# A change to a kernel

A Trainium2 kernel in Tile. Each change is traced through the code before it is run; then its result is given, and at the end why.

## The inputs

From the reference program:

~~~python
D_MODEL = 1024
BATCH = 1
SEQ = 1024
DEPTH = 1
DEC_BATCH = 8
DEC_SEQ = 16
PAST_LEN = 256
CHUNK = 64
D_SSM = 512
SSM_GROUP = 16
N_SSM_GROUPS = D_SSM // SSM_GROUP
SSM_STATE = 64
D_POOL = 256
POOL_WINDOWS = (2, 4, 8, 16)
N_POOL_GROUPS = len(POOL_WINDOWS)
POOL_GROUP = D_POOL // N_POOL_GROUPS
POOL_BUF = max(POOL_WINDOWS) - 1
N_MEM = 256
MEM_HEADS = 4
D_MEM = 256
MEM_HEAD_DIM = D_MEM // MEM_HEADS
D_MIX = D_SSM + D_POOL + D_MEM
N_BRANCH = 3
D_FF = 2816
CONV_W = 3
EPS = 1e-6
DT_MIN = 1e-3
DT_MAX = 1e-1
kernel_name = "hybrid_streaming_encoder_step"
F32 = jnp.float32
~~~

The reference program's inputs, by name, type and shape:

~~~text
x_prompt: float32 [1, 1024, 1024]
x_sample: float32 [8, 16, 1024]
mem_prompt: float32 [1, 256, 1024]
cache_mem_k: float32 [1, 8, 256, 4, 64]
cache_mem_v: float32 [1, 8, 256, 4, 64]
state_ssm_re: float32 [1, 8, 32, 64]
state_ssm_im: float32 [1, 8, 32, 64]
state_pool: float32 [1, 8, 15, 256]
state_conv: float32 [1, 8, 2, 2816]
g_pre1: float32 [1, 1024]
w_in: float32 [1, 1024, 1024]
ssm_lam_re: float32 [1, 32, 64]
ssm_lam_im: float32 [1, 32, 64]
ssm_log_dt: float32 [1, 32]
ssm_b_re: float32 [1, 32, 64, 16]
ssm_b_im: float32 [1, 32, 64, 16]
ssm_c_re: float32 [1, 32, 16, 64]
ssm_c_im: float32 [1, 32, 16, 64]
ssm_d: float32 [1, 512]
w_glu: float32 [1, 512, 512]
b_glu: float32 [1, 512]
w_pool: float32 [1, 4, 64, 64]
pool_scale: float32 [1, 256]
g_mem: float32 [1, 1024]
w_mem_k: float32 [1, 1024, 256]
w_mem_v: float32 [1, 1024, 256]
w_gate: float32 [1, 1024, 3072]
b_gate: float32 [1, 3072]
w_br_ssm: float32 [1, 512, 1024]
w_br_pool: float32 [1, 256, 1024]
w_br_mem: float32 [1, 256, 1024]
w_out: float32 [1, 1024, 1024]
g_post1: float32 [1, 1024]
g_pre2: float32 [1, 1024]
w_ffn_up: float32 [1, 1024, 5632]
w_dw: float32 [1, 3, 2816]
b_dw: float32 [1, 2816]
w_ffn_down: float32 [1, 2816, 1024]
g_post2: float32 [1, 1024]
~~~

## The kernel

This version passes the check below. Parts that the changes do not touch are left out, as marked.

~~~python
from contextlib import ExitStack
import concourse.bass as bass
import concourse.tile as tile
from concourse import mybir
from concourse.masks import make_identity
F32 = mybir.dt.float32
F32R = mybir.dt.float32r
I32 = mybir.dt.int32
AF = mybir.ActivationFunctionType
OP = mybir.AluOpType
AX = mybir.AxisListType
PSUM = bass.MemoryType.PSUM
DRAM = bass.MemoryType.DRAM
NT = 1152
NFF = 22
EPS = 1e-6
NSG = 6
V_GPRE1, V_GPRE2, V_GMEM, V_BGATE, V_BGLU = 0, 8, 16, 24, 48
V_PSCALE, V_D, V_WDW, V_BDW, V_GPOST1, V_GPOST2, V_N = 52, 54, 58, 124, 146, 154, 162
C_INV, C_INVW, C_E16, C_N = 0, 32, 34, 50
LOG2E = 1.4426950408889634
LN2_HI, LN2_LO = 0.693145751953125, 1.42860682030941723212e-6
INV2PI = 0.15915494309189535
PI2_1, PI2_2, PI2_3 = 6.28125, 1.93500518798828125e-3, 3.0199159819567e-7
RMAGIC = 12582912.0
class K:
    def __init__(self, tc, ctx, I, O, dbg=None):
        self.tc, self.nc, self.ctx, self.I, self.O = tc, tc.nc, ctx, I, O
        self.dbg = dbg or {}
        self.const = ctx.enter_context(tc.tile_pool(name="const", bufs=1))
        self.mp = ctx.enter_context(tc.tile_pool(name="m", bufs=9))
        self.raw = ctx.enter_context(tc.tile_pool(name="raw", bufs=3))
        self.w1 = ctx.enter_context(tc.tile_pool(name="w1", bufs=6))
        self.dram = ctx.enter_context(tc.tile_pool(name="dram", bufs=1, space=DRAM))
        self.ps = ctx.enter_context(tc.tile_pool(name="ps", bufs=4, space=PSUM))
    def pc(self):
        return self.ps.tile([128, 512], F32, tag="c", name="pc")
    def sm(self):
        return self.ps.tile([128, 512], F32, tag="s", name="ps")
    def mtile(self, shape, dt=F32, name="mt"):
        return self.mp.tile(shape, dt, tag="m", name=name)
    def rawtile(self, shape, name="rawt"):
        return self.raw.tile(shape, F32, tag="raw", name=name)
    def dump(self, name, ap):
        if name in self.dbg:
            self.nc.sync.dma_start(self.dbg[name], ap)
    def split(self, hi, lo, src, eng=None):
        nc = self.nc
        nc.scalar.activation(hi, src, AF.Copy)
        (eng or nc.vector).tensor_sub(lo, src, hi)
    def load_raw(self, src, shape=(128, 8, 128)):
        r = self.rawtile(list(shape))
        self.nc.sync.dma_start(r, src)
        return r
    def load_w(self, src, shape=(128, 8, 128), pool=None, tag="w", dst=None, r=None):
        pool = pool or self.w1
        if r is None:
            r = self.load_raw(src, shape)
        if dst is None:
            dst = [pool.tile(list(shape), F32R, tag=tag, name=n) for n in ("whi", "wlo")]
        self.split(dst[0], dst[1], r)
        return dst
    def rsqrt(self, pool, ss, n):
        nc = self.nc
        v = pool.tile([128, n], F32, tag="rs_v", name="rs_v", bufs=2)
        nc.vector.tensor_scalar(v, ss, 1.0 / 1024, EPS, op0=OP.mult, op1=OP.add)
        y = pool.tile([128, n], F32, tag="rs_y", name="rs_y", bufs=2)
        t = pool.tile([128, n], F32, tag="rs_t", name="rs_t", bufs=2)
# ... lines 69 to 76 left out
    def row_bcast(self, pool, rs, n, bank=None):
        nc = self.nc
        d = pool.tile([128, n, 128], F32, tag="tmp", name="diag")
        nc.vector.tensor_mul(d, self.ident[:, None, :].to_broadcast([128, n, 128]),
                             rs[:, :, None].to_broadcast([128, n, 128]))
        b = (self.sm() if bank is None else bank)[:, 0:n * 128]
        nc.tensor.matmul(b, self.ones, d.rearrange("p t n -> p (t n)"), start=True, stop=True)
        return b
    def mm3(self, out, whi, wlo, xhi, xlo, start, stop):
        nc = self.nc
        nc.tensor.matmul(out, whi, xhi, start=start, stop=False)
        nc.tensor.matmul(out, whi, xlo, start=False, stop=False)
        nc.tensor.matmul(out, wlo, xhi, start=False, stop=stop)
    def consts(self):
        nc, c = self.nc, self.const
        self.vec = c.tile([128, V_N], F32, name="vec")
        nc.scalar.dma_start(self.vec, self.I["vec"])
        self.cst = c.tile([128, C_N], F32, name="cst")
        nc.scalar.dma_start(self.cst, self.I["cst"])
        self.ident = c.tile([128, 128], F32, name="ident")
        make_identity(nc, self.ident)
        self.ones = c.tile([128, 128], F32, name="ones")
        nc.gpsimd.memset(self.ones, 1.0)
    def feat_split(self, x, hi, lo, col, ks):
        nc = self.nc
        for k in ks:
            g = self.vec[:, col + k:col + k + 1]
            nc.scalar.activation(hi[:, k, :], x[:, k, :], AF.Copy, scale=g)
            nc.vector.scalar_tensor_tensor(lo[:, k, :], x[:, k, :], g, hi[:, k, :], op0=OP.mult, op1=OP.subtract)
    def feat_rms(self, P, x, n, engs):
        nc = self.nc
        ss = self.sm()[:, 0:n]
        for a in range(4):
            sq = P.tile([128, 2, n * 128], F32, tag="sq", name="sq")
            xa = x[:, 2 * a:2 * a + 2]
            if engs[a] is nc.scalar:
                nc.scalar.activation(sq, xa, AF.Square)
            else:
                engs[a].tensor_mul(sq, xa, xa)
            for k in range(2):
                for t in range(n):
                    nc.tensor.matmul(ss[:, t:t + 1], sq[:, k, t * 128:t * 128 + 128], self.ones[:, 0:1],
                                     start=(a, k, t) == (0, 0, 0), stop=(a, k, t) == (3, 1, n - 1))
        return self.rsqrt(P, ss, n)
    def h_load(self, c):
        x = self.mtile([128, 8, 384], F32, "xT")
        for a in range(4):
            self.nc.sync.dma_start(x[:, 2 * a:2 * a + 2], self.I["xT"][c][:, 2 * a:2 * a + 2])
        return x
    def h_split(self, x):
        hi = self.mtile([128, 8, 384], F32R, "hhi")
        lo = self.mtile([128, 8, 384], F32R, "hlo")
        self.hhi.append(hi)
        self.hlo.append(lo)
        self.feat_split(x, hi, lo, V_GPRE1, range(8))
    def h_rms(self, P, c, x, engs):
        rs = self.feat_rms(P, x, 3, engs)
        self.nc.scalar.activation(self.rb[:, c, :], self.row_bcast(P, rs, 3), AF.Copy)
    def proj(self, w, c, nk, xhi, xlo, wk=0, bank=None):
        whi, wlo = w
        b = (self.pc() if bank is None else bank)[:, 0:384]
        for kt in range(nk):
            self.mm3(b, whi[:, wk + kt, :], wlo[:, wk + kt, :], xhi(kt, c), xlo(kt, c), kt == 0, kt == nk - 1)
        return b
    def hx(self):
        return (lambda kt, c: self.hhi[c][:, kt, :]), (lambda kt, c: self.hlo[c][:, kt, :])
    @staticmethod
    def ch(c):
        return slice(c * 384, c * 384 + 384)
    def z_tile(self, w, c):
        return self.proj(w, c, 8, *self.hx())
    def scaled(self, P, c, b):
        sg = P.tile([128, 384], F32, tag="sg", name="sg")
        self.nc.vector.tensor_mul(sg, b, self.rb[:, c, :])
        return sg
    @staticmethod
    def pieces(c):
        return (((0, 2, 0, 144, 0), (2, 1, 0, 96, 288)),
                ((2, 1, 96, 144, 0), (3, 2, 0, 144, 48), (5, 1, 0, 48, 336)),
                ((5, 1, 48, 144, 0), (6, 2, 0, 144, 96)))[c]
    def mem_load(self):
        x = self.mtile([128, 8, 256], F32, "mem")
        for a in range(2):
            self.nc.sync.dma_start(x[:, 4 * a:4 * a + 4], self.I["memT"][:, 4 * a:4 * a + 4])
        return x
    def mem_prep(self, P, x):
        nc = self.nc
        mhi = self.mtile([128, 8, 256], F32R, "mhi")
        mlo = self.mtile([128, 8, 256], F32R, "mlo")
        self.feat_split(x, mhi, mlo, V_GMEM, range(8))
        rs = self.feat_rms(P, x, 2, [nc.gpsimd] * 4)
        rsm = P.tile([128, 2], F32, tag="rsm", name="rsm")
        nc.vector.tensor_copy(rsm, rs)
        rbs = P.tile([128, 256], F32, tag="find", name="rbs")
        nc.scalar.activation(rbs, self.row_bcast(P, rsm, 2), AF.Copy)
        return mhi, mlo, rsm, rbs
    def mem_kv(self, P, mem, nm, ws):
        nc = self.nc
        mhi, mlo, rs, rbs = mem
        kvs = P.tile([128, 2, 256], F32, tag="tmp", name="kvs")
        kv = [self.sm()[:, 0:256] for _ in range(2)]
        for h in range(2):
            whi, wlo = ws[h]
            for o in range(2):
                sl = slice(o * 128, o * 128 + 128)
                for k in range(4):
                    kt = 4 * h + k
                    if nm == "mk":
                        self.mm3(kv[o], whi[:, k, sl], wlo[:, k, sl], mhi[:, kt, :], mlo[:, kt, :], kt == 0, kt == 7)
                    else:
                        self.mm3(kv[o], mhi[:, kt, sl], mlo[:, kt, sl], whi[:, k, :], wlo[:, k, :], kt == 0, kt == 7)
        for o in range(2):
            if nm == "mk":
                nc.vector.tensor_mul(kvs[:, o, :], kv[o], rbs)
            else:
                nc.scalar.activation(kvs[:, o, :], kv[o], AF.Copy, scale=rs[:, o:o + 1])
        nc.sync.dma_start(self.O[nm], kvs)
    def start(self, P, pair, done):
# ... lines 195 to 197 left out
        I = self.I
        V, G = nc.vector, nc.gpsimd
# ... lines 200 to 223 left out
    def ssm_params(self, P):
        nc = self.nc
        V = nc.vector
        self.pp = pp = P
        par = pp.tile([128, 3, 16], F32, name="par", tag="par")
# ... lines 229 to 231 left out
        def T(shape=(128, 16)):
            self.sm_n += 1
            return pp.tile(list(shape), F32, name=f"pr{self.sm_n}", tag=f"pr{self.sm_n}", bufs=1)
# ... lines 235 to 256 left out
        V.tensor_scalar(tn, th, INV2PI, RMAGIC, op0=OP.mult, op1=OP.add)
# ... lines 258 to 272 left out
        def cpow(dst, src, by):
            n = dst[1] - dst[0]
            d, s = slice(9 - dst[1], 9 - dst[0]), slice(9 - src[1], 9 - src[0])
            by = 8 - by
            br = PW[:, 0, by:by + 1, :].to_broadcast([128, n, 16])
            bi = PW[:, 1, by:by + 1, :].to_broadcast([128, n, 16])
            V.tensor_mul(t1[:, :n], PW[:, 0, s], br)
            V.tensor_mul(t2[:, :n], PW[:, 1, s], bi)
            V.tensor_sub(PW[:, 0, d], t1[:, :n], t2[:, :n])
            V.tensor_mul(t1[:, :n], PW[:, 0, s], bi)
            V.tensor_mul(t2[:, :n], PW[:, 1, s], br)
            V.tensor_add(PW[:, 1, d], t1[:, :n], t2[:, :n])
# ... lines 285 to 306 left out
        self.bc = bc = P.tile([128, 4, 16, 16], F32, tag="bc", name="bc")
        nc.sync.dma_start(bc, self.I["bc"])
        tm = P.tile([128, 576], F32, tag="tg", name="tm")[:, :512].rearrange("p (i b c) -> p i b c", i=2, b=16)
        G = nc.gpsimd
# ... lines 311 to 320 left out
        self.h0 = P.tile([128, 2, 16, 8], F32, tag="h0", name="h0")
        nc.sync.dma_start(self.h0, self.I["st"])
        self.fin = P.tile([128, 2, 16], F32, tag="fin", name="fin")
        self.find = P.tile([128, 2, 16, 8], F32, tag="find", name="find")
# ... lines 325 to 327 left out
    def ssm_table(self, P, q):
        V = self.nc.vector
        bq = slice(4 * q, 4 * q + 4)
        W = self.ar[2][:, 1024 * (q % 2):1024 * (q % 2) + 1024].rearrange("p (i b k) -> p i b k", i=2, b=4)
        for i in range(2):
            V.tensor_copy(W[:, i, :, 0], self.w8[i][:, bq])
        L = 1
        while L < 128:
            br = W[:, 0, :, L - 1:L].to_broadcast([128, 4, L])
            bi = W[:, 1, :, L - 1:L].to_broadcast([128, 4, L])
            a = P.tile([128, 256], F32, tag="tw", name="wa")[:, :4 * L].rearrange("p (b k) -> p b k", b=4)
            b = P.tile([128, 256], F32, tag="tw", name="wb")[:, :4 * L].rearrange("p (b k) -> p b k", b=4)
# ... lines 340 to 348 left out
    def ssm_prep(self, P, q):
        nc = self.nc
        G, V = nc.gpsimd, nc.vector
        bq = slice(4 * q, 4 * q + 4)
        PW = self.PW
        def pw(i, t0, n):
            return PW[:, i, t0:t0 + n, bq].rearrange("p t b -> p b t")[:, :, :, None].to_broadcast([128, 4, n, 16])
        def cf(a, n):
            return a[:, bq, None, :].to_broadcast([128, 4, n, 16])
        br, bi = cf(self.bb[:, 0], 8), cf(self.bb[:, 1], 8)
        BA = self.ar[2][:, 2048:3072].rearrange("p (i b t c) -> p i b t c", i=2, b=4, t=8)
        tm = P.tile([128, 576], F32, tag="tg", name="tg")[:, :512].rearrange("p (b t c) -> p b t c", b=4, t=8)
# ... lines 361 to 367 left out
        CA = P.tile([128, 2, 4, 9, 16], F32, tag="CA", name="CA")
        tm = P.tile([128, 576], F32, tag="tg", name="tg").rearrange("p (b t c) -> p b t c", b=4, t=9)
# ... lines 370 to 376 left out
        BAT = ar[:, 0:1024].rearrange("p (b i n) -> p b i n", b=4, i=2)
        for hb in range(2):
            pt = self.sm().rearrange("p (b i n) -> p b i n", b=2, i=2)
            for b in range(2):
                for i in range(2):
                    nc.tensor.transpose(pt[:, b, i, :], BA[:, i, 2 * hb + b].rearrange("p t c -> p (t c)"), self.ident)
            nc.scalar.activation(BAT[:, 2 * hb:2 * hb + 2], pt, AF.Copy)
        Cs = ar[:, 1024:2048].rearrange("p (b g n) -> p b g n", b=4, g=2)
# ... lines 385 to 390 left out
        for g in range(2):
            h = slice(64 * g, 64 * g + 64)
            for b in range(4):
                G.tensor_copy(Bd[h, :, b, :, 2 * b + g], self.bb[h, :, 4 * q + b, :])
        gp = self.sm()[:, 0:128]
        for b in range(4):
            for i in range(2):
                nc.tensor.matmul(gp, Bd[:, i, b].rearrange("p c g -> p (c g)"),
                                 CA[:, i, b, 1:9, :].rearrange("p t c -> p (t c)"),
                                 start=(b, i) == (0, 0), stop=(b, i) == (3, 1))
        gs = P.tile([128, 128], F32, tag="gs", name="gs")
        nc.scalar.activation(gs, gp, AF.Copy)
        e16 = self.cst[:, C_E16:C_E16 + 16]
        V.scalar_tensor_tensor(gs[:, 112:128], e16, self.vec[:, V_D + q:V_D + q + 1], gs[:, 112:128], op0=OP.mult, op1=OP.add)
        DG = self.DG[q]
        nc.sync.dma_start(DG[0:8].rearrange("s c (g d) -> (c g) s d", g=8), gs.rearrange("p (s c) -> p s c", s=8))
        Ts = P.tile([128, 8, 128], F32, tag="CA", name="Ts")
        nc.sync.dma_start(Ts, bass.AP(tensor=DG.tensor, offset=DG.offset, ap=[[128, 128], [2048, 8], [1, 128]]))
        Tq = ar[:, 2048:3072].rearrange("p (g n) -> p g n", g=8)
        nc.scalar.activation(Tq.rearrange("p g (o c) -> p g o c", o=8), Ts.rearrange("p o (g c) -> p g o c", g=8), AF.Copy)
        return BAT, Cs, Tq, self.ssm_table(P, q)
    def ssm_main(self, P, q, D, prep):
        nc = self.nc
        G, V = nc.gpsimd, nc.vector
        BAT, Cs, Tq, W = prep
        U = P.tile([128, 8, 144], F32, tag="U", name="U")
        nc.sync.dma_start(U, D.rearrange("j (c g) k -> (j c) g k", g=8))
        bq = slice(4 * q, 4 * q + 4)
        Sp = [self.sm().rearrange("p (b k) -> p b k", b=4) for _ in range(2)]
        Sd = self.sm()[:, 0:128].rearrange("p (i b k) -> p i b k", i=2, b=4)
        for i in range(2):
            for b in range(4):
                for g in range(2):
                    lt = BAT[:, b, i, 64 * g:64 * g + 64]
                    nc.tensor.matmul(Sp[i][64 * g:64 * g + 64, b, :], lt, U[:, 2 * b + g, 0:128],
                                     start=True, stop=True, tile_position=(0, 64 * g))
                    nc.tensor.matmul(Sd[64 * g:64 * g + 64, i, b, :], lt, U[:, 2 * b + g, 128:144],
                                     start=True, stop=True, tile_position=(0, 64 * g))
        Wr, Wi = W[:, 0], W[:, 1]
        def tmp(n=512, w=4):
            return P.tile([128, 576], F32, tag="tmp", name="tmp")[:, :n].rearrange("p (b k) -> p b k", b=w)
        Vt = P.tile([128, 2, 4, 128], F32, tag="V", name="V")
        a = tmp()
        V.tensor_mul(a, Wr, Sp[0])
        V.tensor_mul(Vt[:, 0], Wi, Sp[1])
        V.tensor_add(Vt[:, 0], Vt[:, 0], a)
        b_ = tmp()
        V.tensor_mul(b_, Wi, Sp[0])
        V.tensor_mul(Vt[:, 1], Wr, Sp[1])
        V.tensor_sub(Vt[:, 1], Vt[:, 1], b_)
        R = tmp()
# ... lines 442 to 444 left out
        Y = Vt
# ... lines 446 to 448 left out
        Xs = P.tile([128, 4, 2, 144], F32, tag="Xs", name="Xs")
        G.memset(Xs[:, :, :, 0:1], 0.0)
        for i in range(2):
            m1, m2 = tmp(), tmp()
            (G if i else V).tensor_mul(m1, Wi if i else Wr, Y[:, 0])
            V.tensor_mul(m2, Wr if i else Wi, Y[:, 1])
            op = OP.add if i else OP.subtract
            for g in range(2):
                h = slice(64 * g, 64 * g + 64)
                V.tensor_tensor(Xs[64 * i:64 * i + 64, :, g, 1:128], m1[h, :, 0:127], m2[h, :, 0:127], op=op)
            V.tensor_tensor(self.fin[:, i, bq], m1[:, :, 127], m2[:, :, 127], op=op)
        A8 = [self.PW[:, i, 0, bq, None].to_broadcast([128, 4, 8]) for i in range(2)]
        Sdv = Sd.rearrange("p i b (s k) -> p i b s k", k=2)
        prev = self.h0[:, :, bq, :]
        sm = P.tile([128, 4, 4, 8], F32, tag="sd", name="sd")
# ... lines 464 to 466 left out
        for k in range(2):
            t1, t2 = sm[:, 0], sm[:, 1]
            cur = sm[:, 2:4] if k == 0 else self.find[:, :, bq, :]
            for i in range(2):
                V.tensor_mul(t1, A8[0], prev[:, i])
                V.tensor_mul(t2, A8[1], prev[:, 1 - i])
                V.tensor_tensor(t1, t1, t2, op=OP.add if i else OP.subtract)
                V.tensor_add(cur[:, i], t1, Sdv[:, i, :, :, k])
            prev = cur
# ... lines 476 to 479 left out
        Yo = P.tile([128, 8, 144], F32, tag="Yo", name="Yo")
        for s in range(3):
            n = min(3, 8 - 3 * s)
            yp = self.sm()
            for g in range(3 * s, 3 * s + n):
                o = yp[:, (g - 3 * s) * 144:(g - 3 * s + 1) * 144]
                nc.tensor.matmul(o, Tq[:, g, :], U[:, g, :], start=True, stop=False)
                nc.tensor.matmul(o, Cs[:, g // 2, g % 2, :], Xs[:, g // 2, g % 2, :], start=False, stop=True)
            nc.scalar.activation(Yo[:, 3 * s:3 * s + n, :], yp[:, 0:144 * n].rearrange("p (g k) -> p g k", k=144),
                                 AF.Gelu_apprx_tanh)
        DY = self.dram.tile([8, 16, 8, 144], F32, tag="DY", name="DY", bufs=4)
        nc.sync.dma_start(DY.rearrange("o c g k -> (o c) g k"), Yo)
        return DY
    def ssm_out(self, P):
        nc = self.nc
        nc.scalar.dma_start(self.O["ssm_p"], self.fin)
        nc.scalar.dma_start(self.O["ssm_s"], self.find)
    def pool_load(self, P, pb):
        nc = self.nc
        E = P.tile([128, 8, 162], F32, tag="U", name="E")
        nc.gpsimd.memset(E[:, :, 0:2], 0.0)
        sp = P.tile([128, 8, 8, 2], F32, tag="pst", name="pst")
        nc.sync.dma_start(sp, self.I["pst"][pb])
        D = self.Dz[4 + pb].rearrange("j p k -> p j k")
        nc.sync.dma_start(E[:, :, 2:130], D[:, :, 0:128])
        dz = P.tile([128, 8, 16], F32, tag="pst", name="dz")
# ... lines 506 to 512 left out
    def shift_add(self, out, x, s, rows=slice(0, 128)):
        V = self.nc.vector
        if s < 8:
            V.tensor_add(out[rows, s:8, :], x[rows, s:8, :], x[rows, 0:8 - s, :])
            V.tensor_add(out[rows, 0:s, 1:162], x[rows, 0:s, 1:162], x[rows, 8 - s:8, 0:161])
        else:
            V.tensor_add(out[rows, :, 1:162], x[rows, :, 1:162], x[rows, :, 0:161])
    def pool_branch(self, P, pb, E):
        nc = self.nc
        V, G = nc.vector, nc.gpsimd
        def grow(src, s, rows=slice(0, 128)):
            t = P.tile([128, 8, 162], F32, tag={2: "Xs", 4: "Yo"}.get(s, "U"), name=f"S{s}")
            G.memset(t[rows, :, 0:1], 0.0)
            self.shift_add(t, src, s, rows)
            return t
        diff = P.tile([128, 8, 144], F32, tag="Xs" if pb else "Yo", name="diff")
        def fin(S, rows):
            w = self.cst[rows, C_INVW + pb:C_INVW + pb + 1]
            tab = self.cst[rows, C_INV + 16 * pb:C_INV + 16 * pb + 16].rearrange("p (j k) -> p j k", j=8)
            V.tensor_mul(S[rows, :, 2:4], S[rows, :, 2:4], tab)
            V.tensor_sub(diff[rows, :, 0:2], S[rows, :, 2:4], E[rows, :, 2:4])
            V.scalar_tensor_tensor(diff[rows, :, 2:128], S[rows, :, 4:130], w, E[rows, :, 4:130], op0=OP.mult, op1=OP.subtract)
            for k in range(2):
                V.scalar_tensor_tensor(diff[rows, :, 128 + k:144:2], S[rows, :, 132 + k:162:4], w,
                                       E[rows, :, 132 + k:162:4], op0=OP.mult, op1=OP.subtract)
        lo, hi = slice(0, 64), slice(64, 128)
        if pb == 0:
            s2 = grow(E, 1)
            s4 = grow(s2, 2, hi)
            fin(s2, lo)
            fin(s4, hi)
        else:
            s2 = grow(E, 1)
            s4 = grow(s2, 2)
            s8 = grow(s4, 4)
            s16 = grow(s8, 8, hi)
            fin(s8, lo)
            fin(s16, hi)
        df = diff.rearrange("p j k -> p (j k)")
        self.dump(f"diff{pb}", df)
        wp = P.tile([128, 128], F32, tag="gs", name="wp")
        nc.sync.dma_start(wp, self.I["w_pool"][pb])
        for c in range(3):
            b = self.sm()[:, 0:384]
            nc.tensor.matmul(b, wp, df[:, self.ch(c)], start=True, stop=True)
            yp = P.tile([128, 384], F32, tag="tmp", name="ypool")
            nc.scalar.activation(yp, b, AF.Copy, scale=self.vec[:, V_PSCALE + pb:V_PSCALE + pb + 1])
            nc.sync.dma_start(self.Dpool[pb][:, self.ch(c)], yp)
    def attention_decode(self, P):
        nc = self.nc
        cq = P.tile([128, 768], F32, tag="CA", name="cq")
# ... lines 564 to 568 left out
        for hp in range(2):
            qd = qdt[:, hp].rearrange("p j (b k) -> p b j k", k=2)
            for e in range(2):
                es = slice(64 * e, 64 * e + 64)
                nc.gpsimd.tensor_copy(Qbd[es, hp, :, e, :].rearrange("p b (j k) -> p b j k", k=2), qd[es])
        sc = [self.sm().rearrange("p (h m) -> p h m", h=2) for _ in range(2)]
        for b in range(8):
            if b % 2 == 0:
                ck = P.tile([128, 2, 2, 256], F32, tag="U", name="ck")
                nc.sync.dma_start(ck, self.I["ck"][b // 2])
            r = 32 * (b % 4)
            for hp in range(2):
                nc.tensor.matmul(sc[b // 4][r:r + 32, hp, :], Qbd[:, hp, b].rearrange("p e s -> p (e s)"),
                                 ck[:, b % 2, hp, :], start=True, stop=True, tile_position=(0, r))
        yield
        mx = P.tile([128, 4], F32, tag="mxd", name="mx")
# ... lines 585 to 587 left out
        rs = P.tile([128, 4], F32, tag="rsum", name="rsum")
        p = P.tile([128, 4, 256], F32, tag="bc", name="pd")
# ... lines 590 to 594 left out
        PT = P.tile([128, 4, 2, 128], F32, tag="V", name="PT")
        for a in range(2):
            t = self.sm().rearrange("p (h m l) -> p h m l", h=2, m=2)
            for h in range(2):
                for m in range(2):
                    nc.tensor.transpose(t[:, h, m, :], p[:, 2 * a + h, m * 128:(m + 1) * 128], self.ident)
            nc.vector.tensor_copy(PT[:, 2 * a:2 * a + 2], t)
        yield
        od = self.sm().rearrange("p (b h s) -> p b h s", b=8, h=2)
        for b in range(8):
            if b % 2 == 0:
                cv = P.tile([128, 2, 2, 256], F32, tag="U", name="cv")
                nc.sync.dma_start(cv, self.I["cv"][b // 2])
            for hp in range(2):
                for m in range(2):
                    nc.tensor.matmul(od[:, b, hp, :], cv[:, b % 2, m, hp * 128:hp * 128 + 128],
                                     PT[:, 2 * (b // 4) + hp, m, 32 * (b % 4):32 * (b % 4) + 32], start=m == 0, stop=m == 1)
        ot = P.tile([128, 2, 8, 16], F32, tag="tmp", name="otd")
# ... lines 613 to 620 left out
    def attention(self, P, pools):
# ... lines 622 to 630 left out
        r = P.tile([128, 2, 256], F32, tag="tmp", name="kr")
        nc.sync.dma_start(r, self.O["mk"])
        self.split(Kh, Kl, r)
        for hp in range(2):
            r = P.tile([128, 8, 128], F32, tag="U", name="qr")
            nc.sync.dma_start(r, self.Dq[hp].rearrange("p (j k) -> p j k", j=8)[:, :, 0:128])
            self.split(Qh[:, hp], Ql[:, hp], r)
        r = P.tile([128, 2, 2, 2, 64], F32, tag="tmp", name="vr")
# ... lines 639 to 643 left out
        sel = P.tile([4, 4, 128], F32R, tag="tg", name="sel")
        nc.vector.tensor_copy(sel, self.ident[0:4, 0:4, None].to_broadcast([4, 4, 128]))
        mx = P.tile([128, 8, 2, 2], F32, tag="mx", name="mx")
        mT = a1[0:4, 2048:3072].rearrange("p (j k) -> p j k", j=8)
        for j in range(8):
            sc = [self.sm().rearrange("p (h m) -> p h m", h=2) for _ in range(2)]
            for e in range(2):
                es = slice(64 * e, 64 * e + 64)
                for hp in range(2):
                    nc.tensor.matmul(sc[e][:, hp, :], Qh[es, hp, j, :], Kh[es, hp, :], start=True, stop=True)
                nc.vector.tensor_reduce(mx[:, j, e, :], sc[e], axis=AX.X, op=OP.max)
            if j == 3:
                next(dec)
        for g in range(2):
            t = self.sm()
            for j in range(4):
                nc.tensor.transpose(t[0:4, j * 128:j * 128 + 128], mx[:, 4 * g + j].rearrange("p e h -> p (e h)"), self.ident)
            nc.scalar.activation(mT[:, 4 * g:4 * g + 4], t[0:4].rearrange("p (j k) -> p j k", j=4), AF.Copy, scale=-1.0)
        next(dec)
        pools[0]()
        n = 0
        for g in range(2):
            gs = slice(4 * g, 4 * g + 4)
            for hp in range(2):
                yt = P.tile([128, 4, 128], F32, tag="tmp", name="yt")
                yf = yt.rearrange("p j k -> p (j k)")
                for e in range(2):
# ... lines 671 to 673 left out
                    for m in range(2):
                        s = self.sm()
                        ms = slice(128 * m, 128 * m + 128)
                        nc.tensor.matmul(s, Kh[es, hp, ms], Qh[es, hp, gs], start=True, stop=False)
                        nc.tensor.matmul(s, Kh[es, hp, ms], Ql[es, hp, gs], start=False, stop=False)
                        nc.tensor.matmul(s, Kl[es, hp, ms], Qh[es, hp, gs], start=False, stop=False)
                        nc.tensor.matmul(s, sel[:, 2 * e + hp, :], mT[:, gs], start=False, stop=True)
                        nc.scalar.activation(pT[:, m, :], s, AF.Exp, scale=0.125)
                    o = self.sm()
                    for m in range(2):
                        nc.tensor.matmul(o, va[:, m, 2 * hp + e, :], pT[:, m, :], start=m == 0, stop=m == 1)
                    nc.vector.reciprocal(yf[es], o[zs])
                    nc.vector.tensor_mul(yf[es], o[es], yf[es])
# ... lines 687 to 690 left out
    def phase1(self):
        nc, tc = self.nc, self.tc
        D = self.dram
        self.Dmem = D.tile([2, 128, NT], F32, name="Dmem")
        self.Dpool = D.tile([2, 128, NT], F32, name="Dpool")
        self.Dz = [D.tile([8, 128, 144], F32, name=f"Dz{m}") for m in range(6)]
        self.DG = [D.tile([16, 16, 128], F32, name=f"DG{q}") for q in range(4)]
        self.Dq = D.tile([2, 128, NT], F32, name="Dq")
        self.Dsg = D.tile([8 + NSG, 3, 128, 384], F32, name="Dsg")
        self.rbs = ExitStack()
        self.rb = self.rbs.enter_context(tc.tile_pool(name="rb", bufs=1)).tile([128, 3, 384], F32, name="rb")
        with ExitStack() as ctx:
            def pool(name, bufs):
                return ctx.enter_context(tc.tile_pool(name=name, bufs=bufs))
            P = _Multi(pool("p1", 1), {"U": pool("p1u", 2), "tmp": pool("p1m", 2), "sg": pool("p1s", 3),
                                       "tw": pool("p1w", 2), "pst": pool("p1t", 2)})
            P.alias = {"sq": "U"}
            def done(m, c, b):
                sg = self.scaled(P, c, b)
                if m >= 6:
                    nc.sync.dma_start(self.Dq[m - 6][:, self.ch(c)], sg)
                    return
                for j, n, k0, k1, col in self.pieces(c):
                    nc.sync.dma_start(self.Dz[m][j:j + n, :, k0:k1].rearrange("j p k -> p j k"),
                                      sg[:, col:col + n * (k1 - k0)].rearrange("p (j k) -> p j k", j=n))
            def z(m):
                w = self.load_w(self.I["w_in"][m])
                for c in range(3):
                    done(m, c, self.z_tile(w, c))
            zero = P.tile([128, 128], F32, tag="gs", name="zero")
# ... lines 721 to 723 left out
            self.pout = P.tile([128, 2, 8, 18], F32, tag="pout", name="pout")
# ... lines 725 to 735 left out
            def pools(pb):
                self.pool_branch(P, pb, self.pool_load(P, pb))
            self.attention(P, [lambda: pools(0), lambda: pools(1)])
            nc.sync.dma_start(self.O["pool"], self.pout)
            for f in range(8 + NSG):
                m = 8 + f if f < 8 else f - 8
                with tc.high_priority():
                    gw = self.load_w(self.I["w_gate"][m])
                for c in range(3):
                    b = self.proj(gw, c, 8, *self.hx())
                    with tc.high_priority():
                        nc.sync.dma_start(self.Dsg[f, c], self.gate(P, m, b, c))
    def gate(self, P, m, b, c):
        sg = self.scaled(P, c, b)
        self.nc.scalar.activation(sg, sg, AF.Sigmoid, bias=self.vec[:, V_BGATE + m:V_BGATE + m + 1])
        return sg
    def load_gate(self, P, f, c):
        sg = P.tile([128, 384], F32, tag="pl", name="sgl")
        self.nc.sync.dma_start(sg, self.Dsg[f, c])
        return sg
    def load_op(self, P, D, nk, c, ssm=False):
        op = []
        for k in range(nk):
            r = self.rawtile([128, 384], "br")
            if ssm:
                for j, n, k0, k1, col in self.pieces(c):
                    for i in range(n):
                        self.nc.sync.dma_start(r[:, col + 144 * i:col + 144 * i + k1 - k0],
                                               D[k][7 - j - i, :, :, k0:k1].rearrange("c g k -> (c g) k"))
            else:
                self.nc.sync.dma_start(r, D[k][:, self.ch(c)])
            op.append(self.split_op(P, r))
        return op
    def split_op(self, P, r):
        t = [P.tile([128, 384], F32R, tag="op", name=n) for n in ("ohi", "olo")]
        self.split(t[0], t[1], r)
        return t
    @staticmethod
    def opx(op):
        return (lambda kt, c: op[c][kt][0]), (lambda kt, c: op[c][kt][1])
    def glu(self, P, w, c):
# ... lines 777 to 779 left out
        for o in range(4):
            b = self.proj(w[o // 2], c, 4, lambda kt, c: y[kt][0], lambda kt, c: y[kt][1], wk=4 * (o % 2))
            sg = P.tile([128, 384], F32, tag="sg", name="sg")
            nc.scalar.activation(sg, b, AF.Sigmoid, bias=self.vec[:, V_BGLU + o:V_BGLU + o + 1])
            ys = P.tile([128, 384], F32, tag="pl", name="ys")
# ... lines 785 to 788 left out
    def branch(self, P, gw, bw, nk, wk, g, f, c, x):
        if gw is None:
            sg = self.load_gate(P, 8 + f, c)
        else:
            sg = self.gate(P, 8 * g + f, self.proj(gw, c, 8, *self.hx()), c)
        b = self.proj(bw, c, nk, *x, wk=wk, bank=self.sm())
        m = self.merged[c][:, f, :]
        if g == 2:
            self.nc.vector.tensor_mul(m, b, sg)
        else:
            self.nc.vector.tensor_mul(sg, b, sg)
            self.nc.gpsimd.tensor_add(m, m, sg)
    def phase_g(self):
        nc, tc = self.nc, self.tc
        with ExitStack() as ctx:
            def pool(name, bufs):
                return ctx.enter_context(tc.tile_pool(name=name, bufs=bufs, reuse_waits="tile"))
            P = _Multi(pool("gp", 1), {"op": pool("gop", 30), "sg": pool("gsg", 4), "pl": pool("gpl", 3)})
# ... lines 807 to 812 left out
            for f in range(8):
# ... lines 814 to 816 left out
                for c in range(3):
                    self.branch(P, gw, bw, 2, 4 * (f % 2), 2, f, c, om)
                    b = self.proj(bw, c, 2, *op, wk=4 * (f % 2) + 2, bank=self.sm())
                    sp = self.load_gate(P, f, c)
                    nc.vector.tensor_mul(sp, b, sp)
# ... lines 822 to 825 left out
            for f0 in range(0, 8, 2):
                gw = []
                for f in (f0, f0 + 1):
                    gw.append(None if f < NSG else self.load_w(self.I["w_gate"][f]))
                    if f == f0:
                        bw = self.load_w(self.I["w_brs"][f // 2])
                for f, c in ([(f, c) for f in (f0, f0 + 1) for c in range(3)] if f0 < 6 else
                             [(f, c) for c in range(3) for f in (f0, f0 + 1)]):
                    self.branch(P, gw[f - f0], bw, 4, 4 * (f - f0), 0, f, c, os)
    def phase_o(self):
        nc, tc = self.nc, self.tc
        V, G = nc.vector, nc.gpsimd
        self.Dx2 = self.dram.tile([3, 8, 128, 384], F32, name="Dx2")
        self.h2hi, self.h2lo = [], []
        with ExitStack() as ctx:
            def pool(name, bufs):
                return ctx.enter_context(tc.tile_pool(name=name, bufs=bufs, reuse_waits="tile"))
            P = _Multi(pool("o", 1), {"wm": pool("owm", 6), "sq": pool("osq", 2), "ssa": pool("oss", 2), "x": pool("ox", 4)})
            mh = []
            for c in range(3):
                hi = self.mtile([128, 8, 384], F32R, "mhi")
                lo = self.mtile([128, 8, 384], F32R, "mlo")
                for k in range(8):
                    self.split(hi[:, k, :], lo[:, k, :], self.merged[c][:, k, :])
                mh.append((hi, lo))
                if c == 0:
                    ws = [self.load_w(self.I["w_out"][f], pool=self.w1 if f < 3 else self.w2 if f < 5 else P,
                                      tag="wm" if f >= 5 else "w") for f in range(8)]
            def sumsq(f, src, ss):
                if f == 0:
                    nc.scalar.activation(ss, src, AF.Square)
                else:
                    sq = P.tile([128, 384], F32, tag="sq", name="sq")
                    nc.scalar.activation(sq, src, AF.Square)
                    G.tensor_add(ss, ss, sq)
            def rms_row(ss):
                s3 = self.sm()[:, 0:3]
                for t in range(3):
                    nc.tensor.matmul(s3[:, t:t + 1], ss[:, t * 128:t * 128 + 128], self.ones[:, 0:1], start=True, stop=True)
                return self.row_bcast(P, self.rsqrt(P, s3, 3), 3)
            for c in range(3):
                oT = self.merged[c]
                ss = P.tile([128, 384], F32, tag="ssa", name="ssa")
                for f in range(8):
                    b = self.proj(ws[f], c, 8, lambda kt, c: mh[c][0][:, kt, :], lambda kt, c: mh[c][1][:, kt, :])
                    nc.scalar.activation(oT[:, f, :], b, AF.Copy)
                    sumsq(f, b, ss)
                rb = rms_row(ss)
                ss2 = P.tile([128, 384], F32, tag="ssa", name="ss2")
                for f in range(8):
                    if f % 2 == 0:
                        x = P.tile([128, 2, 384], F32, tag="x", name="x")
                        nc.sync.dma_start(x, self.I["xT"][c][:, f:f + 2])
                    V.scalar_tensor_tensor(oT[:, f, :], oT[:, f, :], self.vec[:, V_GPOST1 + f:V_GPOST1 + f + 1], rb,
                                           op0=OP.mult, op1=OP.mult)
                    V.tensor_add(oT[:, f, :], oT[:, f, :], x[:, f % 2, :])
                    if f % 2:
                        nc.sync.dma_start(self.Dx2[c, f - 1:f + 1].rearrange("f p n -> p f n"), oT[:, f - 1:f + 1])
                    sumsq(f, oT[:, f, :], ss2)
                rb = rms_row(ss2)
                hi = self.mtile([128, 8, 384], F32R, "h2hi")
                lo = self.mtile([128, 8, 384], F32R, "h2lo")
                self.h2hi.append(hi)
                self.h2lo.append(lo)
                for f in range(8):
                    V.scalar_tensor_tensor(oT[:, f, :], oT[:, f, :], self.vec[:, V_GPRE2 + f:V_GPRE2 + f + 1], rb,
                                           op0=OP.mult, op1=OP.mult)
                    self.split(hi[:, f, :], lo[:, f, :], oT[:, f, :])
    def phase_f(self):
        nc, tc = self.nc, self.tc
        V, G = nc.vector, nc.gpsimd
        self.yacc = [self.mtile([128, 8, 384], F32, f"yacc{c}") for c in range(3)]
        hx = (lambda kt, c: self.h2hi[c][:, kt, :]), (lambda kt, c: self.h2lo[c][:, kt, :])
        with ExitStack() as ctx:
            def pool(name, bufs):
                return ctx.enter_context(tc.tile_pool(name=name, bufs=bufs, reuse_waits="tile"))
            P = _Multi(pool("f", 1), {"ax": pool("fa", 2), "act": pool("fact", 4), "cv": pool("fcv", 2)})
            P.alias = {"sq": "ax", "tmp": "cst"}
            cst = P.tile([128, NFF, 2, 8], F32, tag="cst", name="cstate")
            nc.sync.dma_start(cst, self.I["cstate"])
            stash = P.tile([128, NFF, 2, 17], F32, tag="stash", name="stash")
            class S:
                pass
            def begin(ff):
                s = S()
                s.ff = ff
                s.aw = self.load_w(self.I["w_up"][ff])
                s.gw = self.load_w(self.I["w_up"][NFF + ff])
                s.dw = None
                s.ax = P.tile([128, 10, 144], F32, tag="ax", name="ax")
                s.t = P.tile([128, NT], F32, tag="cv", name="cv")
                s.hi = None
                s.g = {}
                return s
            def wd(s, k):
                return self.vec[:, V_WDW + k * NFF + s.ff:V_WDW + k * NFF + s.ff + 1]
            def up_a(s, c):
                ab = self.proj(s.aw, c, 8, *hx)
                axf = s.ax.rearrange("p j k -> p (j k)")
                nc.scalar.activation(axf[:, 288 + c * 384:672 + c * 384], ab, AF.Copy)
                nc.scalar.activation(s.t[:, self.ch(c)], ab, AF.Identity, scale=wd(s, 2),
                                     bias=self.vec[:, V_BDW + s.ff:V_BDW + s.ff + 1])
            def conv(s):
                ax, t = s.ax, s.t
                axf = ax.rearrange("p j k -> p (j k)")
                G.tensor_copy(ax[:, 0:2, 1:144], ax[:, 8:10, 0:143])
                G.memset(ax[:, 0:2, 0:1], 0.0)
                G.tensor_copy(ax[:, 0:2, 128:144:2], cst[:, s.ff])
                G.tensor_copy(stash[:, s.ff], ax[:, 8:10, 127:144])
                V.scalar_tensor_tensor(t, axf[:, 0:1152], wd(s, 0), t, op0=OP.mult, op1=OP.add)
                V.scalar_tensor_tensor(t, axf[:, 144:1296], wd(s, 1), t, op0=OP.mult, op1=OP.add)
                nc.scalar.activation(t, t, AF.Gelu_apprx_tanh)
                s.dw = self.load_w(self.I["w_down"][s.ff], (128, 1024), pool=self.w2)
            def up_g(s, c):
                s.g[c] = self.proj(s.gw, c, 8, *hx)
            def act(s, c):
                if s.hi is None:
                    s.hi = P.tile([128, NT], F32R, tag="act", name="ahi")
                    s.lo = P.tile([128, NT], F32R, tag="act", name="alo")
                t, ch = s.t, self.ch(c)
                V.tensor_mul(t[:, ch], t[:, ch], s.g[c])
                self.split(s.hi[:, ch], s.lo[:, ch], t[:, ch])
            def down(ss, c, f):
                b = self.sm()[:, 0:384]
                fs = slice(f * 128, f * 128 + 128)
                for i, s in enumerate(ss):
                    self.mm3(b, s.dw[0][:, fs], s.dw[1][:, fs], s.hi[:, self.ch(c)], s.lo[:, self.ch(c)],
                             i == 0, i == len(ss) - 1)
                dst = self.yacc[c][:, f, :]
                if ss[0].ff == 0:
                    nc.scalar.activation(dst, b, AF.Copy)
                else:
                    V.tensor_add(dst, dst, b)
            def final_sum(c, last, fs=range(8)):
                y = self.yacc[c]
                if c not in sums:
                    sums[c] = self.sm()[:, 0:3]
                ss = sums[c]
                for f in fs:
                    down(last, c, f)
                    if f % 2 == 0:
                        sq = P.tile([128, 2, 384], F32, tag="sq", name="sq")
                    nc.scalar.activation(sq[:, f % 2], y[:, f, :], AF.Square)
                    k = f % 2
                    if c < 2:
                        if f % 2 == 0:
                            continue
                        G.tensor_add(sq[:, 0], sq[:, 0], sq[:, 1])
                        k = 0
                    for t in range(3):
                        nc.tensor.matmul(ss[:, t:t + 1], sq[:, k, t * 128:t * 128 + 128], self.ones[:, 0:1],
                                         start=t == 0 and f == (1 if c < 2 else 0), stop=(f, t) == (7, 2))
            def final_out(c):
                y = self.yacc[c]
                with tc.high_priority():
                    rb = self.row_bcast(P, self.rsqrt(P, sums[c], 3), 3, self.pc())
                order = tc.keep_in_program_order if c == 2 else lambda i: i
                add = None
                for f in range(8):
                    if f % 2 == 0:
                        if c < 2:
                            x2 = self.w1.tile([128, 2, 384], F32, tag="w", name="x2r")
                        elif f < 6:
                            x2 = self.rawtile([128, 2, 384], "x2r")
                        else:
                            x2 = P.tile([128, 2, 384], F32, tag="cv", name="x2r")
                        nc.sync.dma_start(x2, self.Dx2[c, f:f + 2].rearrange("f p n -> p f n"))
                    order(V.scalar_tensor_tensor(y[:, f, :], y[:, f, :], self.vec[:, V_GPOST2 + f:V_GPOST2 + f + 1], rb,
                                                 op0=OP.mult, op1=OP.mult))
                    if f % 2 == 0:
                        add = lambda f=f, x2=x2: order(V.tensor_add(y[:, f, :], y[:, f, :], x2[:, 0, :]))
                    else:
                        add()
                        G.tensor_add(y[:, f, :], y[:, f, :], x2[:, 1, :])
                    if c == 2 and f % 2:
                        nc.sync.dma_start(self.O["y"][c, f - 1], y[:, f - 1])
                        nc.sync.dma_start(self.O["y"][c, f], y[:, f])
                    elif f % 2:
                        nc.sync.dma_start(self.O["y"][c, f - 1:f + 1].rearrange("f p n -> p f n"), y[:, f - 1:f + 1])
            sums = {}
            s0, s1 = begin(0), begin(1)
            for c in range(2):
                up_a(s0, c)
            for c in range(2):
                up_g(s0, c)
            for c in range(2):
                up_a(s1, c)
            up_a(s0, 2)
            conv(s0)
            act(s0, 0)
            act(s0, 1)
            up_g(s0, 2)
            act(s0, 2)
            up_a(s1, 2)
            conv(s1)
            prev, cur = s0, s1
            for ff in range(1, NFF - 2):
                for c in range(3):
                    up_g(cur, c)
                    act(cur, c)
                nxt = begin(ff + 1)
                for c in range(3):
                    for f in range(8):
                        down([prev], c, f)
                for c in range(3):
                    up_a(nxt, c)
                conv(nxt)
# ... lines 1033 to 1036 left out
            conv(nxt)
            nc.sync.dma_start(self.O["conv"], stash)
            for c in range(3):
                for f in range(8):
                    down([prev], c, f)
            last = [cur, nxt]
            def gate(c):
                for s in last:
                    up_g(s, c)
                    act(s, c)
            gate(0)
            gate(1)
            final_sum(0, last)
            final_sum(1, last)
            gate(2)
            final_sum(2, last)
            for c in range(3):
                final_out(c)
class _Multi:
    def __init__(self, base, by_tag):
        self.base, self.by, self.alias = base, by_tag, {}
    def tile(self, shape, dt, tag=None, name=None, bufs=None):
        tag = self.alias.get(tag, tag)
        p = self.by.get(tag, self.base)
        kw = {"bufs": bufs} if bufs else {}
        return p.tile(shape, dt, tag=tag, name=name, **kw)
def emit(tc, I, O, dbg=None, stop=99):
    with ExitStack() as ctx:
# ... lines 1065 to 1074 left out
        with tc.tile_pool(name="w2", bufs=4, reuse_waits="tile") as w2:
# ... lines 1076 to 1080 left out
def _rows():
    import numpy as np
    r = np.zeros((8, 144), np.int64)
    for j in range(8):
        r[j, :128] = 8 * np.arange(128) + j
        k = np.arange(16)
        r[j, 128:] = 1024 + (k // 2) * 16 + 8 * (k % 2) + j
    return r.ravel()
def _layout(i):
# ... lines 1090 to 1099 left out
    def cols(v):
        return v.reshape(-1, 128).T
    o["vec"] = c(np.concatenate([
        cols(a["g_pre1"]), cols(a["g_pre2"]), cols(a["g_mem"]), cols(a["b_gate"]), cols(a["b_glu"][0][perm]),
        cols(a["pool_scale"]), cols(a["ssm_d"][0][perm]), cols(a["w_dw"]), cols(a["b_dw"]),
        cols(a["g_post1"]), cols(a["g_post2"])], axis=1))
    cst = np.zeros((128, C_N), f)
    for pb in range(2):
        for p in range(128):
            w = (2, 4, 8, 16)[pb * 2 + p // 64]
            cst[p, C_INVW + pb] = 1.0 / w
            for j in range(8):
                for k in range(2):
                    cst[p, C_INV + pb * 16 + j * 2 + k] = 1.0 / min(w, 8 * k + j + 1)
    cst[np.arange(128), C_E16 + np.arange(128) // 8] = 1.0
    o["cst"] = cst
    def wt(w):
        kk, m = w.shape
        return c(w.reshape(kk // 128, 128, m // 128, 128).transpose(2, 1, 0, 3))
    def grp(w, n):
        m = w.shape[0]
        return c(w.reshape(m // n, n, *w.shape[1:]).transpose(0, 2, 1, 3, 4).reshape(m // n, 128, n * w.shape[2], 128))
# ... lines 1122 to 1138 left out
    def gn(v):
        v = v.reshape(16, 128, *v.shape[2:])
        return v.swapaxes(0, 1)
# ... lines 1142 to 1156 left out
_OUT = {"y": (3, 8, 128, 384), "mk": (128, 2, 256), "mv": (128, 2, 256), "ssm_p": (128, 2, 16),
        "ssm_s": (128, 2, 16, 8), "pool": (128, 2, 8, 18), "conv": (128, NFF, 2, 17)}
def _unlayout(r):
# ... lines 1160 to 1165 left out
    def ung(v):
        v = v.swapaxes(0, 1)
        return v.reshape(32, 64, *v.shape[2:])
    sp = [c(ung(r["ssm_p"][:, i]))[None, None] for i in range(2)]
    ss = [c(ung(r["ssm_s"][:, i]).transpose(2, 0, 1))[None] for i in range(2)]
    pool = r["pool"]
    pp = pool[:, :, :, 0:2].transpose(3, 2, 1, 0).reshape(16, 256)[1:]
# ... lines 1173 to 1176 left out
    return (c(y[:1024])[None], c(y[1024:]).reshape(8, 16, 1024),
            c(mk).reshape(1, 1, 256, 4, 64), c(mv).reshape(1, 1, 256, 4, 64),
            sp[0], sp[1], ss[0], ss[1], c(pp)[None, None], c(pd)[None], c(cp)[None, None], c(cs)[None])
def kernel(**inputs):
    import concourse.bacc as bacc
    from concourse.bass_utils import run_bass_kernel_spmd
    nc = bacc.Bacc("TRN2", target_bir_lowering=False, num_devices=1)
    arrays = _layout(inputs)
    I = {n: nc.dram_tensor(f"in_{n}", a.shape, mybir.dt.from_np(a.dtype), kind="ExternalInput").ap()
         for n, a in arrays.items()}
    O = {n: nc.dram_tensor(f"out_{n}", s, F32, kind="ExternalOutput").ap() for n, s in _OUT.items()}
    with tile.TileContext(nc, schedule_with_timeline_sim=True) as tc:
        emit(tc, I, O)
    r = run_bass_kernel_spmd(nc, [{f"in_{n}": a for n, a in arrays.items()}], core_ids=[0])
    return _unlayout({n: r.results[0][f"out_{n}"] for n in _OUT})
~~~

## The check

Each version is built for the chip and then run in the instruction-level simulator with its race detector on. The run must end, and the outputs must be finite and agree with the reference within bounds. A version can fail by a data race, a semaphore race, a deadlock, NaN or inf, wrong values, a read of memory that it has not written, or a refusal by the build. The simulator fills memory that was never written with NaN and refuses most reads of bytes that still belong to an earlier tile. Tile gives a tile its slot at its first write; tiles of one tag take their slots in the order in which the code first writes them, while other ready work may be reordered; a deadlock over slots is found when the kernel is built.

## Change 1, to the kernel above

~~~diff
--- before.py
+++ after.py
@@ -900,7 +900,7 @@
             def pool(name, bufs):
                 return ctx.enter_context(tc.tile_pool(name=name, bufs=bufs, reuse_waits="tile"))
             P = _Multi(pool("f", 1), {"ax": pool("fa", 2), "act": pool("fact", 4), "cv": pool("fcv", 2)})
-            P.alias = {"sq": "ax", "tmp": "cst"}
+            P.alias = {"sq": "ax", "tmp": "cst", "act2": "ax"}
             cst = P.tile([128, NFF, 2, 8], F32, tag="cst", name="cstate")
             nc.sync.dma_start(cst, self.I["cstate"])
             stash = P.tile([128, NFF, 2, 17], F32, tag="stash", name="stash")
@@ -956,25 +956,24 @@
                     nc.scalar.activation(dst, b, AF.Copy)
                 else:
                     V.tensor_add(dst, dst, b)
-            def final_sum(c, last, fs=range(8)):
+            def final_sum(c, last):
                 y = self.yacc[c]
-                if c not in sums:
-                    sums[c] = self.sm()[:, 0:3]
-                ss = sums[c]
-                for f in fs:
+                ss = sums[c] = self.sm()[:, 0:3]
+                sa = {}
+                for f in range(8):
                     down(last, c, f)
-                    if f % 2 == 0:
-                        sq = P.tile([128, 2, 384], F32, tag="sq", name="sq")
-                    nc.scalar.activation(sq[:, f % 2], y[:, f, :], AF.Square)
-                    k = f % 2
-                    if c < 2:
-                        if f % 2 == 0:
-                            continue
-                        G.tensor_add(sq[:, 0], sq[:, 0], sq[:, 1])
-                        k = 0
+                    i = f % 2 if c == 2 else 0
+                    if i not in sa:
+                        sa[i] = P.tile([128, 384], F32, tag="act2", name="ssf")
+                        nc.scalar.activation(sa[i], y[:, f, :], AF.Square)
+                        continue
+                    sq = P.tile([128, 384], F32, tag="sq", name="sq")
+                    nc.scalar.activation(sq, y[:, f, :], AF.Square)
+                    (V if i else G).tensor_add(sa[i], sa[i], sq)
+                for i in sa:
                     for t in range(3):
-                        nc.tensor.matmul(ss[:, t:t + 1], sq[:, k, t * 128:t * 128 + 128], self.ones[:, 0:1],
-                                         start=t == 0 and f == (1 if c < 2 else 0), stop=(f, t) == (7, 2))
+                        nc.tensor.matmul(ss[:, t:t + 1], sa[i][:, t * 128:t * 128 + 128], self.ones[:, 0:1],
+                                         start=(i, t) == (0, 0), stop=(i, t) == (len(sa) - 1, 2))
             def final_out(c):
                 y = self.yacc[c]
                 with tc.high_priority():
~~~

### Trace

1. The diff, hunk by hunk.
 - Hunk 1: `P.alias` gains `"act2": "ax"`. This touches the tag `ax`, whose pool is `pool("fa", 2)`.
 - Hunk 2, signature: `final_sum(c, last, fs=range(8))` becomes `final_sum(c, last)`. `sums[c]` is now made unconditionally from `self.sm()` (PSUM tag `s`, 4 slots).
 - Hunk 2, body: accumulators `sa[i]`, [128, 384] F32, tag `act2`; index `i = f % 2 if c == 2 else 0`; `sq` shrinks from [128, 2, 384] to [128, 384], tag `sq`; the add runs on V for i = 1 and on G for i = 0.
 - Hunk 2, end: the column-sum matmuls leave the f loop and run once per `sa[i]`, with `start=(i, t) == (0, 0)` and `stop=(i, t) == (len(sa) - 1, 2)`.

2. Callers of the new signature. The printed calls are `final_sum(0, last)`, `final_sum(1, last)` and `final_sum(2, last)`. None passes `fs`, so each call ran f = 0..7 before and does so now. The missing `if c not in sums` matters only for a second call with the same c, and none is printed. Closed.

3. PSUM for the sums. Does the late first write of `sums[c]` disturb tag `s`? It is first written by the matmul after the eight `down` calls, so its slot is taken after those of `down`. Each `down` bank is released once its `V.tensor_add(dst, dst, b)` has read it. By the third call sums[0] and sums[1] hold two of 4 slots, which leaves two for `down`; the third sum then takes one. `final_out` draws its broadcast bank from `self.pc()`, tag `c`. Tags `s` and `c` with 4 banks each make 8 banks, as before. Closed.

4. Accumulate flags. For c = 0, `sa` has one key. (0, 0) gives start True; t = 1 and 2 have start False, into columns 1 and 2 of the same bank. The Trainium skill's PSUM page says that a first matmul clears the written bits of the whole bank on its quadrants, and that a later matmul without the flag overwrites where the bit is clear. Columns 1 and 2 are therefore overwritten and column 0 holds its own sum. For c = 2, i = 0 writes the three columns and i = 1 adds to them, with stop at (1, 2). The arithmetic is right, and M = 128 covers all four quadrants. Closed.

5. Values. For c < 2: f = 0 writes `sa[0]` with the square of y[:, 0, :], and f = 1..7 each add one square, eight in total. For c = 2: `sa[0]` takes f = 0, 2, 4, 6 and `sa[1]` takes f = 1, 3, 5, 7, again eight. The `continue` comes after `down` and after the first square, so no feature is skipped. Closed.

6. Operand legality. `G.tensor_add(sa[0], sa[0], sq)` and the V form have SBUF operands only, all F32 at partition 0. The GpSimd rule against PSUM is not touched, and both VectorE inputs start in one quadrant. Closed.

7. Tag resolution. `_Multi.tile` does `tag = self.alias.get(tag, tag)` once, then `p = self.by.get(tag, self.base)`. `"act2"` gives `"ax"`, `"sq"` gives `"ax"`, and `by["ax"]` is `pool("fa", 2)`. No `bufs` is passed, so `kw` is empty. The accumulators, the squares and the conv inputs `s.ax` thus share two slots. Each slot is sized by [128, 10, 144] F32, 5760 bytes; the new tiles need 1536 bytes. No space is added.

8. Are both slots free when final_sum begins? The two last `s.ax` tiles are read by `conv`: the G copies, the `stash` copy and the two `scalar_tensor_tensor` ops. Then `t` alone carries on. Nothing in `act`, `down` or `gate` reads `s.ax`. Both slots come free without help from final_sum. Closed.

9. First call, c = 0, call the slots A and B.
 - f = 0: `sa[0]` is first written, slot A. It is live until the three matmuls after the loop.
 - f = 1: `sq` takes B; the G add reads it, then B is released.
 - f = 2: the next `sq` needs a slot, and B is the free one. The same holds to f = 7.
 The peak is two live tiles, if a freed slot may be reused out of rotation. A slot allocator that takes from a free pool, as Tile's scheduler does, permits this. After the matmuls A is released. The call c = 1 runs alike, so these two calls do not settle the question.

10. Third call, c = 2, by hand.
 - f = 0: i = 0, `0 not in sa`; `sa[0]` is first written, say in slot A; `continue`.
 - f = 1: i = 1, `1 not in sa`; `sa[1]` is first written, slot B; `continue`.
 - f = 2: i = 0 is in `sa`. `sq` is requested under tag `ax`, and its first write is `nc.scalar.activation(sq, y[:, f, :], AF.Square)`. A and B are both held.
 Can either be released before that write? The release of a tile depends on all its accessors. `sa[0]` is accessed by `tensor_add(sa[0], sa[0], sq)` at f = 2, 4 and 6 and by the matmuls at the end. The f = 2 add reads the `sq` that has no slot. `sa[1]` is accessed by the adds at f = 3, 5 and 7 and by the end matmuls. Its f = 3 add needs the f = 3 `sq`, a tile first written after the f = 2 `sq`, on the same tag.
 The cycle is: `sq` (f = 2) waits for A or B; A waits for an add that reads `sq` (f = 2); B waits for an add on a later `sq` that stands behind this one.

11. Could a reorder dissolve the cycle? First writes of one tag keep code order: sa[0], sa[1], sq(2), sq(3). Moving other ready work changes nothing, because no accessor chain frees A or B without a third slot. `tc.high_priority()` in `final_out` affects only consumers of the finished sums. The left-out lines 1033 to 1036 stand before `conv(nxt)`; the printed lines show neither a third slot of `ax` nor a different `P` in them, and `pool("fa", 2)` is printed.

12. Comparison with the removed code. There each `sq` tile was consumed by its own matmuls within its pair of f, so at most two were live and each was released independently. The change gives two tiles a whole-loop lifetime in a two-slot tag.

13. Ranking. No race, uninitialised read or wrong sum was found. The one fault is the slot cycle at c = 2, f = 2. It is present on every schedule and arises while slots are assigned during the build, before anything is simulated. The forecast is a deadlock over the slots of tag `ax`.

Verdict before the run: it deadlocks (chance of passing: 3 in 100).

### Result

The version deadlocked.

~~~text
DeadlockException: Deadlock detected!
Tile sq_14456 (needed by I-14457, InstActivation from kernel.py::971) is waiting for a slot of tag 'ax' of pool 'fa' (bufs=2); all of that tag's slots are held by ssf_14436, ssf_14446.
If the tiles on a line above must be live at the same time, raise bufs= for their tag or give some of them another tag.
  line 1187, in kernel: with tile.TileContext(nc, schedule_with_timeline_sim=True) as tc:
~~~

## Trying a fix

Step 10 found this fault: `ssf_14436` and `ssf_14446` are `sa[0]` and `sa[1]` at c = 2, and `sq_14456`, needed by I-14457, is the f = 2 square. The message's `bufs=2` confirms two slots of `ax` for three live tiles.

~~~diff
--- before.py
+++ after.py
@@ -968,5 +968,5 @@
                         nc.scalar.activation(sa[i], y[:, f, :], AF.Square)
                         continue
-                    sq = P.tile([128, 384], F32, tag="sq", name="sq")
+                    sq = P.tile([128, 384], F32, tag="cv" if c == 2 else "sq", name="sq")
                     nc.scalar.activation(sq, y[:, f, :], AF.Square)
                     (V if i else G).tensor_add(sa[i], sa[i], sq)
~~~

At c = 2 the squares rotate through the two `cv` slots, free once `gate(2)` has split the last `s.t` tiles; the accumulators keep `ax`. For c < 2 `s.t` still holds `cv`, so those squares stay in `ax`, at most two live. A square needs 1536 bytes of a 4608-byte slot, so no space is added. `x2r` takes `cv` only after the sums. A hidden fault in the late PSUM sums is the remaining, small risk. Chance of passing: 93 in 100.

The patched version passed the check.

The run confirms that no slot cycle is left and that the outputs hold; the patched version was not run on a chip. The patch cures the fault and keeps both accumulators. The squares at c = 2 add no wait on `s.t`, since their `down` already needs its split. Given up is an earlier start of the last `x2r` load, which now follows squares in `cv`. The message's other remedy, raising `bufs=` for the tag, was not tried.

## Why change 1 failed

The rule that decides is in the message: the tiles of one tag that must be live at the same time may not outnumber its `bufs`, here counted after every alias is resolved. Before the change each `sq` was read by matmuls of its own pair of f, so no tile of the tag had to outlive the next square and two slots were enough.

On a chip. The build stops while the instructions are being ordered, so no program exists and nothing reaches a chip.

The trace in hindsight. Step 10 decided the case and holds. Step 7 recounts correctly: 10 × 144 × 4 = 5760 bytes and 384 × 4 = 1536 bytes. Step 9's reuse of a freed slot out of rotation fits the message, since two `ssf` tiles can hold both slots for good only at c = 2, so the build had got past the calls for c < 2, and it fits the patched version, whose calls for c < 2 still rely on it. Step 11 could not see the left-out lines before `conv(nxt)` and said so; its verdict does not depend on them. The failing build left the sums and flags of steps 4 and 5 untested; the patched version's agreement with the reference supports them.

To carry over. When a per-iteration temporary is turned into accumulators that live across a loop, resolve every tag alias and count the accumulators, one temporary and any other tile of the tag that must still be live against `bufs`, for each branch that changes how many accumulators exist.
